# A change to a kernel

A Trainium2 kernel in raw Bass. Each change is traced through the code before it is run; then its result is given, and at the end why.

## The inputs

From the reference program:

~~~python
D_MODEL = 1024
BATCH = 1
SEQ = 256
DEPTH = 2
EPS = 1e-6
CONV_WIDTH = 4
LRU_WIDTH = D_MODEL // 2
LRU_BLOCKS = 8
LRU_BLOCK = LRU_WIDTH // LRU_BLOCKS
LRU_C = 8.0
ATT_HEAD_DIM = 64
ATT_Q_HEADS = (D_MODEL // 2) // ATT_HEAD_DIM
ATT_KV_HEADS = 2
ATT_GROUPS = ATT_Q_HEADS // ATT_KV_HEADS
ATT_Q_WIDTH = ATT_Q_HEADS * ATT_HEAD_DIM
ATT_KV_WIDTH = ATT_KV_HEADS * ATT_HEAD_DIM
WINDOW = 128
ROPE_THETA = 10000.0
EVEN_IN_COLS = 2 * LRU_WIDTH + ATT_Q_WIDTH + 2 * ATT_KV_WIDTH
EVEN_MIX_WIDTH = LRU_WIDTH + ATT_Q_WIDTH
D_FF_DENSE = 2816
GDN_HEADS = 8
GDN_HEAD_DIM = 128
GDN_WIDTH = GDN_HEADS * GDN_HEAD_DIM
GDN_CHUNK = 64
ODD_IN_COLS = 4 * GDN_WIDTH + 2 * GDN_HEADS
N_EXPERTS = 8
TOP_K = 2
D_FF_EXPERT = 3584
N_EVEN = (DEPTH + 1) // 2
N_ODD = DEPTH // 2
HEAD_DIM = 64
N_HEADS = D_MODEL // HEAD_DIM
HEADS_A = (N_HEADS * 3) // 8
HEADS_B = N_HEADS // 4
HEADS_C = N_HEADS - HEADS_A - HEADS_B
D_A = HEADS_A * HEAD_DIM
D_B = HEADS_B * HEAD_DIM
CONV_A_WIDTH = 31
def setup_inputs(seed=0):
    out = dict(first_inputs(seed))
    for name, value in second_inputs(seed + 1).items():
        if name != "x":
            out[name + "_2"] = value
    return out
def setup_inputs(seed=0):
    import zlib
    import numpy as np
    out = dict(_drawn_inputs(seed))
    spreads = {}
    factors = {'e_k_norm': 7.249}
    for name, (base, spread) in spreads.items():
        noise = np.random.default_rng([zlib.crc32(name.encode()), seed]).standard_normal(out[name].shape)
        drawn = base * np.exp(spread * noise) if base else spread * noise
        out[name] = jnp.asarray(drawn.astype(out[name].dtype))
    for name, factor in factors.items():
        out[name] = (out[name] * factor).astype(out[name].dtype)
    return out
~~~

## The kernel

This version passes the check below. Parts that the changes do not touch are left out, as marked.

~~~python
from contextlib import ExitStack
import numpy as np
# ... lines 3 to 8 stand in the diff
AX = mybir.AxisListType
P = 128
SEQ, D = 256, 1024
NT = SEQ // P
KT = D // P
HALF = 512
# ... lines 15 to 17 left out
LT = LRU // P
CONV = 4
HQ, HKV, DH = 8, 2, 64
HK = HQ + HKV
LRU_C = 8.0
NEG = -1e30
# ... lines 24 to 29 stand in the diff
FC = 512
NC = FE // FC
DA, DB, DC = 384, 256, 384
AT = DA // P
TAPS_A, TAPS_C = 31, 3
HB = 4
LAYERS2 = 2
def columns(items):
    at, where = 0, {}
    for name, width in items:
        where[name] = (at, at + width)
        at += width
    return where, at
# ... lines 43 to 46 left out
SMALL_COLS, SMALL_W = columns([
    ("g0", KT), ("g1", KT), ("g2", KT), ("g3", KT),
# ... lines 49 to 53 left out
SMALL2_COLS, SMALL2_W = columns([
    ("g0", KT), ("g1", KT), ("g2", KT), ("conv_a_w", AT * TAPS_A), ("conv_a_b", AT),
# ... lines 56 to 72 left out
def place(nc, ctx, w):
    m = Place()
    def sb(name, width, dt=F32):
        return ctx.enter_context(nc.sbuf_tensor(name, [P, width], dt))
    def cut(t, at, *dims):
        n = 1
        for d in dims:
            n *= d
        ap = t[:, at:at + n]
        if len(dims) == 2:
            return ap.rearrange("p (a b) -> p a b", b=dims[1])
        if len(dims) == 3:
            return ap.rearrange("p (a b c) -> p a b c", b=dims[1], c=dims[2])
        return ap
    m.w = w
    m.sig = Signals(nc, ctx)
    m.ps = [ctx.enter_context(nc.psum_tensor(f"bank{i}", [P, HALF], F32)) for i in range(8)]
    m.mslot = [sb(f"mslot{i}", KT * HALF) for i in range(4)]
    m.res = cut(sb("res", NT * D), 0, NT, D)
    m.xn = cut(sb("xn", NT * D), 0, NT, D)
    m.xT = cut(sb("xT", KT * SEQ), 0, KT, SEQ)
    consts = sb("consts", CONST_W)
    small = sb("small", SMALL_W)
    small2 = sb("small2", LAYERS2 * SMALL2_W)
    m.consts, m.small, m.small2 = consts, small, small2
    m.c = {n: consts[:, a:b] for n, (a, b) in CONST_COLS.items()}
    m.s = {n: small[:, a:b] for n, (a, b) in SMALL_COLS.items()}
    m.s2 = [{n: small2[:, l * SMALL2_W + a:l * SMALL2_W + b] for n, (a, b) in SMALL2_COLS.items()}
            for l in range(LAYERS2)]
    stats = sb("stats", 32)
    m.ss, m.ms, m.sd, m.rstd = stats[:, 0:2], stats[:, 2:4], stats[:, 4:6], stats[:, 6:8]
    tiny = sb("tiny", 400)
# ... lines 105 to 117 stand in the diff
    e_in, e_out, o_in, o_out = w["e_w_in"][0], w["e_w_out"][0], w["o_w_in"][0], w["o_w_out"][0]
    out = [cols(e_in, 0, 512), cols(e_in, 512, 1024), cols(e_in, 1024, 1536), cols(e_in, 1536, 1792)]
    out += [cols(e_out, 0, 512), cols(e_out, 512, 1024)]
    out += [cols(o_in, 512 * i, 512 * i + 512) for i in range(8)]
    out += [cols(o_out, 0, 512), cols(o_out, 512, 1024)]
    for l in range(LAYERS2):
        w_in, w_out, at = w["w_in_2"][l], w["w_out_2"][l], 0
        for width in (DA, DA, 2 * DB, DC, DC, DC):
            out.append(cols(w_in, at, at + width))
            at += width
        out += [cols(w_out, 0, 512), cols(w_out, 512, 1024)]
    return out
B_EVEN, B_ODD, B_SECOND = 0, 6, 16
# ... lines 131 to 134 left out
    if i >= 4:
        block_used(sp, m, i - 4)
    if i >= B_SECOND and i < B_SECOND + 4:
        sp.wait_ge(m.sig["r_end"], 1)
    sp.dma_start(mblock(m, i), m.blocks[i][0]).then_inc(m.sig[f"m_in{i % 4}"], 16)
def block_used(eng, m, i):
# ... lines 141 to 169 stand in the diff
        dve.wait_ge(s["small_in"], 16)
    else:
        dve.drain()
    dve.tensor_tensor_reduce(m.xn[:, 0, :], m.res[:, 0, :], m.res[:, 0, :], 1.0, 0.0, ALU.mult, ALU.add,
                             m.ss[:, 0:1])
    dve.drain()
    dve.wait_ge(s["n_ss"], u + 1)
    dve.tensor_scalar(m.ms, m.ss, 1.0 / D, EPS, ALU.mult, ALU.add).then_inc(s["n_ms"], 1)
    dve.wait_ge(s["n_std"], u + 1)
    dve.reciprocal(m.rstd, m.sd).then_inc(s["n_rstd"], 1)
# ... lines 180 to 192 stand in the diff
        act.wait_ge(s["small_in"], 16)
    else:
        act.wait_ge(s["res_ready"], u)
    act.activation(m.xn[:, 1, :], m.res[:, 1, :], ACT.Square, accum_out=m.ss[:, 1:2]).then_inc(s["n_ss"], 1)
    act.wait_ge(s["n_ms"], u + 1)
    act.activation(m.sd, m.ms, ACT.Sqrt).then_inc(s["n_std"], 1)
# ... lines 199 to 204 stand in the diff
        for k in (2 * b, 2 * b + 1):
            act.activation(m.xT[:, k, :], m.ps[b][:, (k % 2) * SEQ:(k % 2 + 1) * SEQ], ACT.Copy,
                           scale=gain[:, k:k + 1]).then_inc(s["n_xT_a"], 1)
def norm_pe(pe, m, u):
    s = m.sig
    if u == 0:
        pe.wait_ge(s["const_in"], 16)
    pe.wait_ge(s["n_xn_d"], u + 1)
    pe.wait_ge(s["n_xn_a"], u + 1)
    for b in range(4):
        for k in (2 * b, 2 * b + 1):
            for t in range(NT):
# ... lines 217 to 224 stand in the diff
        block_in(pe, m, i + half)
        for t in range(NT):
            for k in range(KT):
                last = pe.matmul(m.ps[4 + 2 * t + half][:, :], yT[:, k, t * P:(t + 1) * P],
                                 mblock(m, i + half)[:, k, :], start=(k == 0), stop=(k == KT - 1))
            if t == NT - 1:
                last.then_inc(s[f"m_used{(i + half) % 4}"], 1)
            else:
                last.then_inc(s["o_done"], 1)
def out_dve(dve, m, i, n, scale=1.0):
    s = m.sig
    for half in range(2):
        for t in range(NT):
            if t == NT - 1:
                block_used(dve, m, i + half)
            else:
                dve.wait_ge(s["o_done"], 2 * n + half + 1)
            r = m.res[:, t, half * HALF:(half + 1) * HALF]
            last = dve.tensor_tensor(r, m.ps[4 + 2 * t + half][:, :], r, ALU.add)
# ... lines 244 to 274 stand in the diff
    gate(1)
    down(0, first=True)
    up(1)
    with pe.Fori(2, NU) as u:
        gate(u)
# ... lines 280 to 303 stand in the diff
            r = m.res[:, t, half * HALF:(half + 1) * HALF]
            last = dve.scalar_tensor_tensor(r, m.ps[4 + 2 * t + half][:, :], scale, r, ALU.mult, ALU.add)
    last.then_inc(s["res_ready"], 1)
def softplus_head(dve, x, neg, mag):
    dve.tensor_scalar(neg, x, -1.0, None, ALU.mult)
    dve.drain()
# ... lines 310 to 330 left out
def steps(names):
    value, seen = {}, []
    for i, name in enumerate(names.split()):
        seen.append(name)
# ... lines 335 to 338 left out
def even_mem(m):
    e = Place()
    e.xc, e.gl, e.rg, e.gi = (m.scr(i * 1024, LT, SEQ) for i in range(4))
    e.aa, e.th, e.hh = (m.scr(i * 1024, LT, SEQ) for i in range(4, 7))
# ... lines 343 to 355 left out
    e.pT1 = m.xT.rearrange("p k t -> p (k t)").rearrange("p (n h q) -> p n h q", n=2, h=HQ)
# ... lines 357 to 360 left out
def even_pe(pe, m):
    s, e, c = m.sig, even_mem(m), m.c
    for i, bank in ((0, 0), (1, 2)):
        block_in(pe, m, i)
        for j in range(LT):
            for k in range(KT):
                last = pe.matmul(m.ps[bank + j // 2][:, (j % 2) * SEQ:(j % 2 + 1) * SEQ],
                                 mblock(m, i)[:, k, j * P:(j + 1) * P], m.xT[:, k, :],
                                 start=(k == 0), stop=(k == KT - 1))
        last.then_inc(s[f"m_used{i}"], 1)
    for i in (2, 3):
        block_in(pe, m, i)
        width = m.blocks[i][1]
        for t in range(NT):
            for k in range(KT):
                last = pe.matmul(m.ps[2 * i + t][:, 0:width], m.xT[:, k, t * P:(t + 1) * P],
# ... lines 377 to 380 left out
    for bank, name, done in ((0, "w_a", "e_r"), (2, "w_i", "e_i")):
        for j in range(LT):
            last = pe.matmul(m.ps[bank + j // 2][:, (j % 2) * SEQ:(j % 2 + 1) * SEQ],
                             m.s[name][:, j * P:(j + 1) * P], e.xc[:, j, :], start=True, stop=True)
        last.then_inc(s[done], 1)
# ... lines 386 to 394 left out
    def score(n, h, bank, at):
        rows = slice((h % 2) * DH, (h % 2 + 1) * DH)
        return pe.matmul(m.ps[bank][:, at:at + (n + 1) * P], e.qT[rows, h // 2, n * P:(n + 1) * P],
                         e.kT[rows, h // (HQ // HKV), 0:(n + 1) * P], start=True, stop=True)
    for h in range(HQ):
        last = score(0, h, 4 + h % 2, (h // 2) * P)
    last.then_inc(s["e_sc"], 1)
    for h in range(4):
        last = score(1, h, 6 + h % 2, (h // 2) * 2 * P)
# ... lines 404 to 406 left out
        last = score(1, h, 4 + h % 2, (h // 2 - 2) * 2 * P)
# ... lines 408 to 410 left out
        last = pe.transpose(m.ps[4 + h // 4][:, (h % 4) * P:(h % 4 + 1) * P], e.p0[:, h, :], c["ident"])
        if h % 4 == 3:
            last.then_inc(s["e_pT"], 1)
    for n in range(2):
        for h in range(HQ):
            bank = (6, 7, 0, 1)[2 * n + h // 4]
            last = pe.transpose(m.ps[bank][:, (h % 4) * P:(h % 4 + 1) * P], e.p1[:, h, n * P:(n + 1) * P], c["ident"])
# ... lines 418 to 433 left out
def even_act(act, m):
    s, e = m.sig, even_mem(m)
    act.wait_ge(s["e_dve"], E_DVE["lamabs", 1])
    act.activation(e.lexp, e.lmag, ACT.Exp, scale=-1.0).then_inc(s["e_act"], 1)
# ... lines 438 to 443 left out
    for bank, out, bias, wait in ((0, e.rg, "b_a", "e_r"), (2, e.gi, "b_i", "e_i")):
        act.wait_ge(s[wait], 1)
        for j in range(LT):
            act.activation(out[:, j, :], m.ps[bank + j // 2][:, (j % 2) * SEQ:(j % 2 + 1) * SEQ], ACT.Sigmoid,
                           bias=m.s[bias][:, j:j + 1]).then_inc(s["e_act"], 1)
    act.wait_ge(s["e_qkT"], 1)
    for t in range(NT):
        act.activation(e.qT[:, :, t * P:(t + 1) * P], m.ps[4 + t][:, :].rearrange("p (a t) -> p a t", a=4),
                       ACT.Copy).then_inc(s["e_act"], 1)
    act.wait_ge(s["e_dve"], E_DVE["L", 1])
    act.activation(e.aa, e.rg, ACT.Exp).then_inc(s["e_act"], 1)
    act.activation(e.th, e.rg, ACT.Tanh, scale=-1.0).then_inc(s["e_act"], 1)
    act.wait_ge(s["e_dve"], E_DVE["u2", 1])
    act.activation(e.th, e.hh, ACT.Sqrt).then_inc(s["e_act"], 1)
# ... lines 458 to 465 left out
    for i, bank in ((1, 4), (3, 6), (5, 0)):
        act.wait_ge(s["e_pT"], i)
        out = e.pT0[:, 0:4, :] if i == 1 else e.pT1[:, i // 4, 0:4, :]
        act.activation(out, m.ps[bank][:, :].rearrange("p (a t) -> p a t", a=4), ACT.Copy).then_inc(s["e_act"], 1)
    act.wait_ge(s["e_o"], 1)
    act.activation(e.yT[:, LT:KT, 0:P], m.ps[2][:, :].rearrange("p (a t) -> p a t", a=4),
                   ACT.Copy).then_inc(s["e_act"], 1)
def even_dve(dve, m):
# ... lines 474 to 494 left out
    for t in range(NT):
        dve.tensor_copy(e.q10[:, t, 0:HALF], m.ps[4 + t][:, :])
        dve.tensor_copy(e.q10[:, t, HALF:HK * DH], m.ps[6 + t][:, 0:P])
# ... lines 498 to 512 left out
    for t in range(NT):
# ... lines 514 to 516 left out
        for a, op in ((0, ALU.subtract), (1, ALU.add)):
# ... lines 518 to 522 left out
        k = e.qr[:, t, HALF:HK * DH].rearrange("p (h d) -> p h d", h=HKV)
        last = dve.tensor_copy(e.kd[:, t].rearrange("p h (a d) -> p h a d", a=2), bc(k, 2, 2))
# ... lines 525 to 536 left out
    for half in range(2):
        dve.wait_ge(s["e_sc"], 2 + half)
        for b in range(2):
            bank = (6, 4)[half] + b
            dve.scalar_tensor_tensor(p1[:, b, 2 * half:2 * half + 2], m.ps[bank][:, :].rearrange("p (a k) -> p a k", a=2),
# ... lines 542 to 548 left out
    dve.tensor_tensor(e.es, sm["sinks"], e.mx, ALU.subtract)
# ... lines 550 to 552 left out
    dve.tensor_tensor(e.hh, e.aa, e.aa, ALU.mult)
    dve.tensor_tensor(e.gi, e.gi, e.xc, ALU.mult)
    dve.drain()
    dve.scalar_tensor_tensor(e.hh, e.hh, 1.0, e.th, ALU.add, ALU.mult).then_inc(s["e_dve"], 1)
# ... lines 557 to 559 left out
    for j in range(LT):
        dve.tensor_tensor_scan(e.hh[:, j, :], e.aa[:, j, :], e.gi[:, j, :], 0.0, ALU.mult, ALU.add)
    dve.drain()
    dve.tensor_tensor(e.yT[:, 0:LT, :], e.hh, e.gl, ALU.mult).then_inc(s["e_dve"], 1)
# ... lines 564 to 571 left out
    for i, bank in ((2, 5), (4, 7), (6, 1)):
        dve.wait_ge(s["e_pT"], i)
        out = e.pT0[:, 4:8, :] if i == 2 else e.pT1[:, i // 2 - 2, 4:8, :]
        dve.tensor_copy(out, m.ps[bank][:, :].rearrange("p (a t) -> p a t", a=4)).then_inc(s["e_dve"], 1)
# ... lines 576 to 578 left out
def odd_mem(m):
# ... lines 580 to 583 left out
    o.K, o.BK, o.Q, o.QD, o.BGK, o.BV, o.KD, o.knT, o.bkT, o.qnT, o.qdT, o.dec, o.gb, o.TT, o.S = buf[:15]
# ... lines 585 to 587 left out
    o.sg = m.xT.rearrange("p k t -> p (k t)").rearrange("p (t d) -> p t d", t=NT)
    names = "x neg mag ex z z2 p sp ea eb beta g eG ekd ss sd r oss osd orr".split()
    o.v = {n: m.tiny(16 * i, 16) for i, n in enumerate(names)}
# ... lines 591 to 593 left out
def heads4(bank):
    return bank[:, :].rearrange("p (h e) -> p h e", h=4)
def odd_pe(pe, m):
    s, o, c = m.sig, odd_mem(m), m.c
    w_ab = m.s["w_ab"].rearrange("p (k n) -> p k n", k=KT)
    for t in range(NT):
        for k in range(KT):
            last = pe.matmul(m.ps[0][:, t * 16:(t + 1) * 16], m.xT[:, k, t * P:(t + 1) * P], w_ab[:, k, :],
                             start=(k == 0), stop=(k == KT - 1))
    last.then_inc(s["d_ab"], 1)
    for b in range(6):
# ... lines 605 to 608 left out
        for j in range(4):
            for k in range(KT):
                last = pe.matmul(m.ps[2 + 2 * (b % 2) + j // 2][:, (j % 2) * SEQ:(j % 2 + 1) * SEQ],
                                 mblock(m, i)[:, k, j * P:(j + 1) * P], m.xT[:, k, :],
# ... lines 613 to 619 left out
    for half in range(2):
        i = B_ODD + 6 + half
        block_in(pe, m, i)
        for t in range(NT):
            for k in range(KT):
                last = pe.matmul(m.ps[((6, 7), (0, 1))[half][t]][:, :], m.xT[:, k, t * P:(t + 1) * P],
                                 mblock(m, i)[:, k, :], start=(k == 0), stop=(k == KT - 1))
        last.then_inc(s[f"m_used{i % 4}"], 1)
    for t in range(NT):
# ... lines 629 to 641 left out
        for part, bank in ((0, 4), (1, 6), (2, 0)):
            for h in range(GH):
                last = pe.transpose(m.ps[bank + h // 4][:, (h % 4) * P:(h % 4 + 1) * P],
# ... lines 645 to 648 left out
        if t == 1:
            pe.wait_ge(s["d_pool"], 2)
            back.append((o.QD, 2))
        for src, bank in back:
            for h in range(GH):
                last = pe.transpose(m.ps[bank + h // 4][:, (h % 4) * P:(h % 4 + 1) * P], src[:, h, :], c["ident"])
# ... lines 655 to 657 left out
        for rhs, bank in ((o.bkT, 4), (o.qnT, 6)):
            for h in range(GH):
                last = pe.matmul(m.ps[bank + h // 4][:, (h % 4) * P:(h % 4 + 1) * P], o.knT[:, h, :], rhs[:, h, :],
# ... lines 661 to 667 left out
        for k in range(1, NLEV):
# ... lines 669 to 679 left out
            for g in range(2):
                pe.wait_ge(s["d_Yc"], n + g + 1)
                for h in range(4 * g, 4 * g + 4):
                    cols = slice((h % 4) * P, (h % 4 + 1) * P)
                    if k < NLEV - 1:
                        pe.matmul(m.ps[2 + g][:, cols], o.TT[:, h, :], o.Y[:, h, :], start=True, stop=True)
                    last = pe.matmul(m.ps[4 + g][:, cols], o.Y[:, h, :], o.TT[:, h, :], start=True, stop=True)
# ... lines 687 to 705 left out
        for h in range(GH):
            cols = slice((h % 4) * P, (h % 4 + 1) * P)
            if t == 1:
                pe.matmul(m.ps[2 + h // 4][:, cols], o.qdT[:, h, :], o.S[:, h, :], start=True, stop=False)
            last = pe.matmul(m.ps[2 + h // 4][:, cols], o.AT[:, h, :], o.U[:, h, :], start=(t == 0), stop=True)
# ... lines 711 to 725 left out
def odd_pool(pool, m):
    s, o, v = m.sig, odd_mem(m), odd_mem(m).v
    for t in range(NT):
        pool.wait_ge(s["d_tok"], t + 1)
        pool.wait_ge(s["d_eG"], 1)
        th = slice(t * GH, (t + 1) * GH)
# ... lines 732 to 743 left out
def odd_norm_act(act, m, o, t):
    act.wait_ge(m.sig["d_oss"], t + 1)
    th = slice(t * GH, (t + 1) * GH)
    act.activation(o.v["osd"][:, th], o.v["oss"][:, th], ACT.Sqrt).then_inc(m.sig["d_osd"], 1)
def odd_act(act, m):
    s, o, v = m.sig, odd_mem(m), odd_mem(m).v
    act.wait_ge(s["d_gabs"], 1)
    act.activation(v["ex"], v["mag"], ACT.Exp, scale=-1.0)
    act.activation(v["ea"], m.s["a_log"], ACT.Exp)
    act.activation(v["eb"].rearrange("p (t h) -> p t h", t=NT), o.ab.rearrange("p (t n) -> p t n", t=NT)[:, :, GH:16],
                   ACT.Exp, scale=-1.0)
# ... lines 755 to 759 left out
    for half in range(2):
        block_used(act, m, B_ODD + 6 + half)
    for half in range(2):
        for t in range(NT):
            act.activation(o.sg[:, t, half * HALF:(half + 1) * HALF], m.ps[((6, 7), (0, 1))[half][t]][:, :], ACT.Silu)
# ... lines 765 to 769 left out
    for t in range(NT):
# ... lines 771 to 773 left out
        for g in range(2):
            act.activation(o.Q[:, 4 * g:4 * g + 4, :], heads4(m.ps[4 + g]), ACT.Copy).then_inc(s["d_Qa"], 1)
        act.wait_ge(s["d_ms"], t + 1)
        act.activation(v["sd"], v["ss"], ACT.Sqrt).then_inc(s["d_sd"], 1)
        for i, (out, bank) in enumerate(((o.knT, 4), (o.qnT, 0))):
            act.wait_ge(s["d_tr2"], 3 * t + 1 + 2 * i)
            for g in range(2):
                last = act.activation(out[:, 4 * g:4 * g + 4, :], heads4(m.ps[bank + g]), ACT.Copy)
            last.then_inc(s["d_tr2a"], 1)
        for g in range(2):
            act.wait_ge(s["d_T0p"], 2 * t + g + 1)
            act.activation(o.T[:, 4 * g:4 * g + 4, :], heads4(m.ps[g]), ACT.Copy).then_inc(s["d_T0a"], 1)
        for k in range(1, NLEV):
            n = 2 * ((NLEV - 1) * t + k - 1)
            for g in range(2):
                act.wait_ge(s["d_Y"], n + g + 1)
                act.activation(o.Y[:, 4 * g:4 * g + 4, :], heads4(m.ps[g]), ACT.Copy).then_inc(s["d_Yc"], 1)
# ... lines 791 to 793 left out
        for g in range(2):
            last = act.activation(o.U[:, 4 * g:4 * g + 4, :], heads4(m.ps[g]), ACT.Copy)
        last.then_inc(s["d_Ua"], 1)
        if t == 1:
            act.wait_ge(s["d_W"], 1)
            for g in range(2):
                last = act.activation(o.WT[:, 4 * g:4 * g + 4, :], heads4(m.ps[6 + g]), ACT.Copy)
            last.then_inc(s["d_Wa"], 1)
        act.wait_ge(s["d_O"], t + 1)
        for g in range(2):
            last = act.activation(o.o[:, t, 4 * g:4 * g + 4, :], heads4(m.ps[2 + g]), ACT.Copy)
        last.then_inc(s["d_oev"], 1)
        if t == 0:
            act.wait_ge(s["d_S"], 1)
            for g in range(2):
                last = act.activation(o.S[:, 4 * g:4 * g + 4, :], heads4(m.ps[4 + g]), ACT.Copy)
            last.then_inc(s["d_Sa"], 1)
    odd_norm_act(act, m, o, 1)
    for t in range(NT):
        act.wait_ge(s["d_otr"], t + 1)
        act.activation(o.yT[:, 0:4, t * P:(t + 1) * P], heads4(m.ps[4 * (1 - t)]), ACT.Copy).then_inc(s["d_ota"], 1)
def odd_dve(dve, m):
# ... lines 816 to 833 left out
    for b in range(6):
# ... lines 835 to 846 left out
        if b == 3:
# ... lines 848 to 850 left out
            dve.tensor_tensor(o.G[:, 16:32], o.G[:, 16:32], o.G[:, 0:16], ALU.subtract).then_inc(s["d_Gs"], 1)
            dve.tensor_copy(o.gb, bc(th("g", 0), 2, P)).then_inc(s["d_gb"], 1)
    for t in range(NT):
# ... lines 854 to 893 left out
        for i, (out, bank) in enumerate(((o.LT, 4), (o.AT, 6))):
# ... lines 895 to 897 left out
            for g in range(2):
                last = dve.tensor_tensor(out[:, 4 * g:4 * g + 4, :], heads4(m.ps[bank + g]),
# ... lines 900 to 905 left out
        dve.tensor_tensor(o.TT, bc(c["ident"], 1, GH), o.TT, ALU.subtract).then_inc(s["d_T0"], 1)
        for k in range(1, NLEV):
            n = 2 * ((NLEV - 1) * t + k - 1)
            for g in range(2):
                dve.wait_ge(s["d_Z"], n + g + 1)
                hs = slice(4 * g, 4 * g + 4)
                if k < NLEV - 1:
                    dve.tensor_tensor(o.T[:, hs, :], o.T[:, hs, :], heads4(m.ps[2 + g]), ALU.subtract)
                dve.tensor_tensor(o.TT[:, hs, :], o.TT[:, hs, :], heads4(m.ps[4 + g]), ALU.subtract)
# ... lines 915 to 921 left out
        else:
            dve.wait_ge(s["d_WS"], 1)
            dve.wait_ge(s["d_Ua"], 2)
            for g in range(2):
                hs = slice(4 * g, 4 * g + 4)
                last = dve.tensor_tensor(o.U[:, hs, :], o.U[:, hs, :], heads4(m.ps[4 + g]), ALU.subtract)
# ... lines 928 to 933 left out
def odd_norm_dve(dve, m, o, t):
    s, x = m.sig, o.o[:, t]
    th = slice(t * GH, (t + 1) * GH)
# ... lines 937 to 950 left out
def moe_mem(m):
# ... lines 952 to 956 left out
    r.silu = m.scr(1792, FC)
    r.h = m.scr(2304, FC)
    r.hT = m.scr(2816, FC // P, P)
    r.y = m.scr(3328, D)
# ... lines 961 to 963 left out
    at = [0]
    def tiny(n):
        at[0] += n
        return m.tiny(at[0] - n, n)
    te = lambda ap: ap.rearrange("p (t e) -> p t e", t=NT)
    r.lg, r.eq, r.sel1, r.sel2, r.sel, r.lg2, r.gate, r.rk1 = (te(tiny(NT * NE)) for _ in range(8))
# ... lines 970 to 974 left out
def moe_load(sp, m):
# ... lines 976 to 979 left out
    def gate_up(q, e, c):
        sp.wait_ge(s["r_gdone"], q * NC + c + 1)
        sp.dma_start(r.wg, wg[bass.ds(e, 1), :, :, bass.ds(c * FC, FC)].rearrange("e p k f -> p (e k) f")).then_inc(s["r_gin"], 16)
        sp.wait_ge(s["r_udone"], q * NC + c + 1)
        sp.dma_start(r.wu, wu[bass.ds(e, 1), :, :, bass.ds(c * FC, FC)].rearrange("e p k f -> p (e k) f")).then_inc(s["r_uin"], 16)
    def down(q, e, c, slot, used):
        sp.wait_ge(s["r_ddone"], used)
        sp.dma_start(r.wd[slot], wd[bass.ds(e, 1), :, bass.ds(c * (FC // P), FC // P), :]
                     .rearrange("e p k n -> p (e k) n")).then_inc(s[f"r_din{slot}"], 16)
    def expert(q, e):
        gate_up(q, e, 0)
        gate_up(q, e, 1)
        down(q, e, 0, 0, q * NC + 1)
        gate_up(q, e, 2)
        down(q, e, 1, 1, q * NC + 1)
        with sp.Fori(1, 3) as j:
            gate_up(q, e, 2 * j + 1)
            down(q, e, 2 * j, 0, q * NC + 2 * j)
            gate_up(q, e, 2 * j + 2)
            down(q, e, 2 * j + 1, 1, q * NC + 2 * j + 1)
        down(q, e, NC - 1, 0, q * NC + NC - 1)
    sp.wait_ge(s["r_q"], 1)
    rounds = sp.value_load(m.q_int[0:1, 1:2], min_val=1, max_val=2)
    with sp.Fori(0, rounds) as n:
        with sp.Fori(0, NE) as e:
            expert(n * NE + e, e)
def moe_steps(eng, m):
    eng.wait_ge(m.sig["r_q"], 1)
    return eng.value_load(m.q_int[0:1, 0:1], min_val=NE, max_val=2 * NE)
def moe_pe(pe, m):
    s, r, c = m.sig, moe_mem(m), m.c
    router = m.s["router"].rearrange("p (k e) -> p k e", k=KT)
    for t in range(NT):
        for k in range(KT):
            last = pe.matmul(m.ps[0][:, t * NE:(t + 1) * NE], m.xT[:, k, t * P:(t + 1) * P], router[:, k, :],
# ... lines 1015 to 1032 left out
    def inner(bank, w, arrived, done, i):
        pe.wait_ge(s[arrived], i * 16 + 16)
        for k in range(KT):
            last = pe.matmul(m.ps[bank][:, :], r.xgT[:, k, :], w[:, k, :], start=(k == 0), stop=(k == KT - 1))
        last.then_inc(s[done], 1)
# ... lines 1038 to 1042 left out
    def down(i, slot, uses, first=False, final=False):
        pe.wait_ge(s["r_hTd"], i + 1)
        pe.wait_ge(s[f"r_din{slot}"], uses * 16)
        for k in range(FC // P):
            for half in range(2):
                last = pe.matmul(m.ps[3 + half][:, :], r.hT[:, k, :], r.wd[slot][:, k, half * HALF:(half + 1) * HALF],
                                 start=first and k == 0, stop=final and k == FC // P - 1)
        last.then_inc(s["r_ddone"], 1)
    def chunk(i, slot, uses, first=False):
        pe.wait_ge(s["r_silu"], i)
        inner(0, r.wg, "r_gin", "r_gdone", i)
        turn(i - 1)
        inner(1, r.wu, "r_uin", "r_udone", i)
        down(i - 1, slot, uses, first=first)
    gather(0)
    with pe.Fori(0, steps) as q:
# ... lines 1059 to 1061 left out
        inner(0, r.wg, "r_gin", "r_gdone", i)
        inner(1, r.wu, "r_uin", "r_udone", i)
# ... lines 1064 to 1067 left out
        chunk(i + 1, 0, q * 4 + 1, first=True)
        chunk(i + 2, 1, q * 3 + 1)
        with pe.Fori(1, 3) as j:
# ... lines 1071 to 1073 left out
        down(i + NC - 1, 0, q * 4 + 4, final=True)
# ... lines 1075 to 1078 left out
        for t in range(NT):
            for half in range(2):
                pe.matmul(m.ps[(5, 6, 7, 2)[2 * t + half]][:, :], r.ohT[:, t * P:(t + 1) * P],
                          r.y[:, half * HALF:(half + 1) * HALF], start=True, stop=True).then_inc(s["r_scat"], 1)
    pe.drain().then_inc(s["r_end"], 1)
def moe_act(act, m):
# ... lines 1085 to 1088 left out
    def gathered(n):
        act.wait_ge(s["r_gath"], n + 1)
        for k in range(4):
            last = act.activation(r.xgT[:, k, :], m.ps[0][:, k * P:(k + 1) * P], ACT.Copy, scale=m.s["g3"][:, k:k + 1])
        last.then_inc(s["r_xga"], 1)
    def silu(i):
        act.wait_ge(s["r_gdone"], i + 2)
        act.wait_ge(s["r_h"], i + 1)
        act.activation(r.silu, m.ps[0][:, :], ACT.Silu).then_inc(s["r_silu"], 1)
    gathered(0)
    with act.Fori(0, steps) as q:
        silu(q * NC)
        act.wait_ge(s["r_ohT"], q + 1)
        act.activation(r.ohT, m.ps[7][:, 0:SEQ], ACT.Copy).then_inc(s["r_ohTa"], 1)
        with act.Fori(1, NC) as c:
            silu(q * NC + c)
        act.wait_ge(s["r_ddone"], q * NC + NC + 1)
        act.activation(r.y[:, 0:HALF], m.ps[3][:, :], ACT.Copy).then_inc(s["r_ya"], 1)
        gathered(q + 1)
def moe_dve(dve, m):
# ... lines 1109 to 1128 left out
    dve.tensor_tensor(r.ex, r.m2, r.m1, ALU.subtract).then_inc(s["r_e"], 1)
# ... lines 1130 to 1139 left out
    dve.tensor_tensor(r.gate, r.sel1, r.sel2, ALU.add)
# ... lines 1141 to 1145 left out
    for n in range(2):
        cols = slice(n * NE, (n + 1) * NE)
        dve.tensor_scalar(r.rank[:, :, cols], r.rk1, -1.0 - n * P, None, ALU.add)
        dve.tensor_copy(r.gates[:, :, cols], r.gate)
# ... lines 1150 to 1158 left out
    def one_hot(n):
        for t in range(NT):
            rank, gate = r.rank[:, t, bass.ds(n, 1)], r.gates[:, t, bass.ds(n, 1)]
            dve.tensor_scalar(r.oh[:, t, :], c["iota"], rank, None, ALU.is_equal)
            dve.tensor_scalar(r.ohg[:, t, :], c["iota"], rank, gate, ALU.is_equal, ALU.mult)
# ... lines 1164 to 1170 left out
    def hidden(i):
        dve.wait_ge(s["r_udone"], i + 2)
        dve.wait_ge(s["r_silu"], i + 1)
        dve.tensor_tensor(r.h, r.silu, m.ps[1][:, :], ALU.mult).then_inc(s["r_h"], 1)
    def turned(i):
        dve.wait_ge(s["r_hT"], i + 1)
        dve.tensor_copy(r.hT, m.ps[2][:, :].rearrange("p (j t) -> p j t", j=FC // P)).then_inc(s["r_hTd"], 1)
# ... lines 1178 to 1180 left out
    with dve.Fori(0, steps) as q:
        hidden(q * NC)
        with dve.Fori(1, NC) as ch:
            turned(q * NC + ch - 1)
            hidden(q * NC + ch)
# ... lines 1186 to 1189 left out
        dve.tensor_copy(r.y[:, HALF:D], m.ps[4][:, :]).then_inc(s["r_yd"], 1)
        gathered(q + 1)
        for t in range(NT):
            for half in range(2):
                dve.wait_ge(s["r_scat"], q * 4 + 2 * t + half + 1)
                x = m.res[:, t, half * HALF:(half + 1) * HALF]
                last = dve.tensor_tensor(x, x, m.ps[(5, 6, 7, 2)[2 * t + half]][:, :], ALU.add)
# ... lines 1197 to 1199 left out
def second_mem(m):
# ... lines 1201 to 1208 left out
    c.xh = m.scr(8080, NT, DA)
# ... lines 1210 to 1217 left out
def two_banks(m, bank, x, i):
    if i == 0:
        return m.ps[bank][:, :].rearrange("p (a t) -> p a t", a=2), x[:, 0:2, :]
    return m.ps[bank + 1][:, 0:SEQ], x[:, 2, :]
def second_pe(pe, m, l):
    s, c, base = m.sig, second_mem(m), B_SECOND + 8 * l
    def project(j, bank):
        block_in(pe, m, base + j)
        for a in range(AT):
            for k in range(KT):
                last = pe.matmul(m.ps[bank + a // 2][:, (a % 2) * SEQ:(a % 2 + 1) * SEQ],
                                 mblock(m, base + j)[:, k, a * P:(a + 1) * P], m.xT[:, k, :],
# ... lines 1230 to 1234 left out
    for t in range(NT):
        for k in range(KT):
            last = pe.matmul(m.ps[4 + t][:, :], m.xT[:, k, t * P:(t + 1) * P], mblock(m, base + 2)[:, k, :],
# ... lines 1238 to 1244 left out
    for t in range(NT):
        for h in range(HB):
            at = t * DB + h * 64
            last = pe.matmul(m.ps[4][:, at:at + 64], c.ws[:, h, :], c.v[:, t, h * 64:(h + 1) * 64],
# ... lines 1249 to 1251 left out
    for j in range(DB // P):
        for t in range(NT):
            at = j * SEQ + t * P
            last = pe.transpose(m.ps[5][:, at:at + P], c.y[:, t, j * P:(j + 1) * P], m.c["ident"])
# ... lines 1256 to 1262 left out
    for t in range(NT):
        pe.wait_ge(s["c_xh"], 2 * l + t + 1)
        for a in range(AT):
            last = pe.transpose(m.ps[2 + t][:, a * P:(a + 1) * P], c.xh[:, t, a * P:(a + 1) * P], m.c["ident"])
# ... lines 1267 to 1271 left out
def second_act(act, m, l):
# ... lines 1273 to 1276 left out
        last = act.activation(dst, src, ACT.Sigmoid)
# ... lines 1278 to 1280 left out
        last = act.activation(c.g[:, t, :], m.ps[4 + t][:, :], ACT.Gelu_apprx_tanh)
    last.then_inc(s["c_gb"], 1)
    for j, bank, out in ((3, 6, c.cbs), (4, 0, c.ccs), (5, 2, c.cxs)):
        block_used(act, m, base + j)
        for i in range(2):
            src, dst = two_banks(m, bank, out, i)
            last = act.activation(dst, src, ACT.Copy)
# ... lines 1288 to 1292 left out
    act.activation(c.mixT[:, AT:AT + 2, :], m.ps[5][:, :].rearrange("p (j t) -> p j t", j=2),
                   ACT.Copy).then_inc(s["c_ybT"], 1)
    act.wait_ge(s["c_ms"], 2 * l + 2)
    act.activation(c.sd[:, 2:4], c.var[:, 2:4], ACT.Sqrt).then_inc(s["c_sd"], 1)
    for t in range(NT):
        act.wait_ge(s["c_tr2"], 2 * l + t + 1)
        for a in range(AT):
            last = act.activation(c.mixT[:, a, t * P:(t + 1) * P], m.ps[2 + t][:, a * P:(a + 1) * P], ACT.Silu,
                                  scale=p["ln_a_g"][:, a:a + 1], bias=p["ln_a_b"][:, a:a + 1])
    last.then_inc(s["c_ya"], 1)
def second_dve(dve, m, l):
# ... lines 1304 to 1346 left out
    for t in range(NT):
        dve.tensor_scalar(c.xh[:, t, :], m.ps[t][:, 0:DA], c.mv[2 + t][:, 0:1], c.r[:, 2 + t:3 + t],
                          ALU.subtract, ALU.mult).then_inc(s["c_xh"], 1)
# ... lines 1350 to 1361 left out
def second_gate_scale(dve, m, c, l, p):
# ... lines 1363 to 1365 left out
    for t in range(NT):
        dve.tensor_scalar(c.v[:, t, :], c.g[:, t, DB:2 * DB], c.mv[t][:, 0:1], c.r[:, t:t + 1],
                          ALU.subtract, ALU.mult)
# ... lines 1369 to 1384 left out
            pool.tensor_tensor(c.zacc, c.zacc, c.zt, ALU.add)
            pool.drain()
    pool.tensor_tensor(c.mixT[:, AT + 2:KT, :], c.zacc, c.cbs, ALU.mult).then_inc(s["c_yc"], 1)
NAMES = [
    "x", "e_w_in", "e_w_out", "e_ffn_w_gate", "e_ffn_w_up", "e_ffn_w_down", "o_w_in", "o_w_out",
    "o_moe_w_gate", "o_moe_w_up", "o_moe_w_down", "ffn1_w_gate_2", "ffn1_w_up_2", "ffn1_w_down_2",
# ... lines 1391 to 1396 stand in the diff
        m.blocks = mix_blocks(w)
        s = m.sig
        gain2 = [[m.s2[l][f"g{i}"] for i in range(3)] for l in range(LAYERS2)]
        block = ctx.enter_context(nc.Block())
        @block.sync
        def _(sp):
# ... lines 1403 to 1420 left out
            if STAGES >= 5:
                for l in range(LAYERS2):
                    first = B_SECOND + 8 * l
                    def ahead(first=first):
                        for i in range(first, first + 4):
                            load_block(sp, m, i)
                    ffn_load(sp, m, 1 + 2 * l, w["ffn1_w_gate_2"][l], w["ffn1_w_up_2"][l], w["ffn1_w_down_2"][l], ahead)
                    for i in range(first + 4, first + 8):
# ... lines 1429 to 1432 left out
                sp.dma_start(final_gain(m), w["final"]).then_inc(s["final_in"], 16)
# ... lines 1434 to 1457 left out
                    norm_pe(pe, m, 5 + 3 * l)
                    second_pe(pe, m, l)
                    norm_pe(pe, m, 6 + 3 * l)
                    ffn_pe(pe, m, 2 + 2 * l)
        @block.scalar
        def _(act):
# ... lines 1464 to 1470 stand in the diff
                odd_act(act, m)
            if STAGES >= 4:
                norm_act(act, m, 3, m.s["g3"])
# ... lines 1474 to 1484 stand in the diff
        def _(dve):
# ... lines 1486 to 1492 stand in the diff
                odd_dve(dve, m)
            if STAGES >= 4:
                norm_dve(dve, m, 3, m.s["g3"])
                moe_dve(dve, m)
# ... lines 1497 to 1507 stand in the diff
                dve.wait_ge(s["n_xn_a"], 11)
                for t in range(NT):
                    last = dve.tensor_tensor(m.xn[:, t, :], m.xn[:, t, :], final_gain(m), ALU.mult)
                dve.drain().then_inc(s["out_ready"], 1)
        @block.gpsimd
        def _(pool):
# ... lines 1514 to 1518 left out
def final_gain(m):
    return m.xT.rearrange("p k t -> p (k t)")[:, 0:D]
def constants():
    i = np.arange(P)
    f = np.float32
    half = DH // 2
    inv = (f(10000.0) ** (-np.arange(half, dtype=f) / f(half))).astype(f)
    ang = np.arange(SEQ, dtype=f)[:, None] * inv[None, :]
    turn = lambda a: a.astype(f).reshape(NT, P, half).transpose(1, 0, 2).reshape(P, NT * half)
    level = []
    for k in range(NLEV):
        level.append((((i[None, :] >> k) & 1) == 1) & ((i[:, None] >> k) == (i[None, :] >> k) - 1))
    q, k = i[:, None] + P, np.arange(2 * P)[None, :]
    parts = {
# ... lines 1533 to 1543 left out
    return np.concatenate([parts[n] for n in CONST_COLS], 1).astype(f)
# ... lines 1545 to 1550 left out
def block_diagonal(a):
    out = np.zeros((P, LT, P), a.dtype)
    for h in range(a.shape[0]):
        r = slice((h % 2) * 64, (h % 2 + 1) * 64)
        out[r, h // 2, r] = a[h]
    return out.reshape(P, LT * P)
def kernel(**inputs):
# ... lines 1558 to 1560 left out
    parts = {
        "g0": by_partition(a["ln_mix"][0]), "g1": by_partition(a["ln_ffn"][0]),
# ... lines 1563 to 1575 left out
    small = np.concatenate([parts[n] for n in SMALL_COLS], 1)
    small2 = []
    for l in range(LAYERS2):
        parts = {
            "g0": by_partition(a["ffn1_norm_2"][l]), "g1": by_partition(a["mix_norm_2"][l]),
# ... lines 1581 to 1587 left out
        small2.append(np.concatenate([parts[n] for n in SMALL2_COLS], 1))
# ... lines 1589 to 1591 left out
    arrays["final"] = np.ascontiguousarray(rows(a["final_norm_2"]))
    arrays["consts"] = np.ascontiguousarray(constants())
    nc = bacc.Bacc("TRN2", target_bir_lowering=False, num_devices=1)
    w = {n: nc.dram_tensor(f"in_{n}", v.shape, F32, kind="ExternalInput").ap() for n, v in arrays.items()}
    out = nc.dram_tensor("out_x", (1, SEQ, D), F32, kind="ExternalOutput").ap()
# ... lines 1597 to 1599 left out
~~~

## The check

Each version is built for the chip and then run in the instruction-level simulator with its race detector on. The run must end, and the outputs must be finite and agree with the reference within bounds. A version can fail by a data race, a semaphore race, a deadlock, NaN or inf, wrong values, a read of memory that it has not written, or a refusal by the build. The simulator fills memory that was never written with NaN and refuses most reads of bytes that still belong to an earlier tile.

## Change 1, to the kernel above

~~~diff
--- before.py
+++ after.py
@@ -3,6 +3,7 @@
 import concourse.bass as bass
 from concourse import mybir
 F32 = mybir.dt.float32
+F32R = mybir.dt.float32r
 I32 = mybir.dt.int32
 ALU = mybir.AluOpType
 ACT = mybir.ActivationFunctionType
@@ -24,6 +25,7 @@
 DFF = 2816
 FU = 256
 NU = DFF // FU
+PIECE = KT * FU
 GH = 8
 NLEV = 7
 NE, FE = 8, 3584
@@ -105,13 +107,20 @@
     m.tiny = lambda i, n: tiny[:, i:i + n]
     m.q_int = sb("q_int", 2, I32)
     R = 23600
-    scratch = sb("scratch", R)
-    m.scr = lambda at, *dims: cut(scratch, at, *dims)
-    f0 = R - 3 * KT * FU
-    m.fslot = [cut(scratch, f0 + i * KT * FU, KT, FU) for i in range(2)]
-    m.fslot.append(cut(scratch, f0 + 2 * KT * FU, FU // P, D))
-    m.f_limit = f0
+    with nc.sbuf_tensor("scratch", [P, R], F32) as scratch:
+        m.scr = lambda at, *dims: cut(scratch, at, *dims)
+    f0 = R - 3 * PIECE
+    m.splits = {u: i for i, u in enumerate((1, 4, 6, 7, 9))}
+    m.fslot = [m.scr(f0 + i * PIECE, PIECE) for i in range(3)]
+    m.whi = [sb(f"weights_hi{i}", PIECE, F32R) for i in range(3)]
+    m.wlo = [sb(f"weights_lo{i}", PIECE, F32R) for i in range(3)]
+    m.xh, m.xl = cut(sb("x_hi", KT * SEQ, F32R), 0, KT, SEQ), cut(sb("x_lo", KT * SEQ, F32R), 0, KT, SEQ)
+    m.hh, m.hl = sb("hidden_hi", HALF, F32R), sb("hidden_lo", HALF, F32R)
     return m
+def split_product(pe, out, stationary, moving, start, stop):
+    pe.matmul(out, stationary[0], moving[0], start=start, stop=False)
+    pe.matmul(out, stationary[0], moving[1], start=False, stop=False)
+    return pe.matmul(out, stationary[1], moving[0], start=False, stop=stop)
 def mix_blocks(w):
     def cols(t, a, b):
         return t[:, a:b].rearrange("(k p) n -> p k n", p=P), b - a
@@ -141,29 +150,47 @@
     eng.wait_ge(m.sig[f"m_used{i % 4}"], i // 4 + 1)
 def block_in(pe, m, i):
     pe.wait_ge(m.sig[f"m_in{i % 4}"], 16 * (i // 4 + 1))
+def ffn_piece(kind, u):
+    if isinstance(u, int) and u == 0 and kind != "down":
+        return {"gate": 0, "up": 1}[kind]
+    if isinstance(u, int) and u == NU - 1 and kind == "down":
+        return 3 * NU - 1
+    return 3 * u + {"gate": -1, "down": 3, "up": 1}[kind]
+KINDS = {"gate": 0, "up": 1, "down": 2}
 def ffn_load(sp, m, v, w_gate, w_up, w_down, between):
+    s = m.sig
     g = w_gate.rearrange("(k p) f -> p k f", p=P)
     up = w_up.rearrange("(k p) f -> p k f", p=P)
     dn = w_down.rearrange("(k p) n -> p k n", p=P)
-    at = v * NU
+    inner = lambda i: m.fslot[i].rearrange("p (k f) -> p k f", k=KT)
+    def free(kind, u):
+        if isinstance(u, int) and u == 0:
+            if v > 0:
+                sp.wait_ge(s["f_lo"], 3 * NU * (v - 1) + ffn_piece(kind, NU - 1) + 1)
+        elif isinstance(u, int):
+            sp.wait_ge(s["f_lo"], 3 * NU * v + ffn_piece(kind, u - 1) + 1)
+        elif kind == "down":
+            sp.wait_ge(s["f_lo"], 3 * NU * v + 3 * u + 1)
+        else:
+            sp.wait_ge(s["f_lo"], 3 * NU * v + 3 * u - {"gate": 3, "up": 1}[kind])
     def gate_up(u):
-        if not (v == 0 and isinstance(u, int) and u == 0):
-            sp.wait_ge(m.sig["f_gdone"], u + at)
-        sp.dma_start(m.fslot[0], g[:, :, bass.ds(u * FU, FU)]).then_inc(m.sig["f_gin"], 16)
-        if not (v == 0 and isinstance(u, int) and u == 0):
-            sp.wait_ge(m.sig["f_udone"], u + at)
-        sp.dma_start(m.fslot[1], up[:, :, bass.ds(u * FU, FU)]).then_inc(m.sig["f_uin"], 16)
+        free("gate", u)
+        sp.dma_start(inner(0), g[:, :, bass.ds(u * FU, FU)]).then_inc(s["f_gin"], 16)
+        free("up", u)
+        sp.dma_start(inner(1), up[:, :, bass.ds(u * FU, FU)]).then_inc(s["f_uin"], 16)
     def down(u):
-        if not (v == 0 and isinstance(u, int) and u == 0):
-            sp.wait_ge(m.sig["f_ddone"], u + at)
-        sp.dma_start(m.fslot[2], dn[:, bass.ds(u * (FU // P), FU // P), :]).then_inc(m.sig["f_din"], 16)
+        free("down", u)
+        sp.dma_start(m.fslot[2].rearrange("p (k n) -> p k n", n=D),
+                     dn[:, bass.ds(u * (FU // P), FU // P), :]).then_inc(s["f_din"], 16)
     gate_up(0)
     down(0)
     between()
-    with sp.Fori(1, NU) as u:
+    gate_up(1)
+    down(1)
+    with sp.Fori(2, NU) as u:
         gate_up(u)
         down(u)
-def norm_dve(dve, m, u, gain):
+def norm_dve(dve, m, u, gain, split=None):
     s = m.sig
     if u == 0:
         dve.wait_ge(s["x_in"], 16)
@@ -180,13 +207,21 @@
     dve.drain()
     dve.tensor_scalar(m.xn[:, 0, :], m.res[:, 0, :], m.rstd[:, 0:1], None, ALU.mult).then_inc(s["n_xn_d"], 1)
     if gain is None:
+        return
+    if split is not None:
+        split()
+        for k in range(KT):
+            dve.wait_ge(s["n_xh"], KT * m.splits[u] + k + 1)
+            last = dve.scalar_tensor_tensor(m.xl[:, k, :], m.ps[k // 2][:, (k % 2) * SEQ:(k % 2 + 1) * SEQ],
+                                            gain[:, k:k + 1], m.xh[:, k, :], ALU.mult, ALU.subtract)
+        last.then_inc(s["n_xl"], 1)
         return
     for b in (0, 2):
         dve.wait_ge(s["n_tr"], 4 * u + b + 1)
         for k in (2 * b, 2 * b + 1):
             dve.tensor_scalar(m.xT[:, k, :], m.ps[b][:, (k % 2) * SEQ:(k % 2 + 1) * SEQ], gain[:, k:k + 1],
                               None, ALU.mult).then_inc(s["n_xT_d"], 1)
-def norm_act(act, m, u, gain):
+def norm_act(act, m, u, gain, split=None):
     s = m.sig
     if u == 0:
         act.wait_ge(s["x_in"], 16)
@@ -199,6 +234,13 @@
     act.wait_ge(s["n_rstd"], u + 1)
     act.activation(m.xn[:, 1, :], m.res[:, 1, :], ACT.Copy, scale=m.rstd[:, 1:2]).then_inc(s["n_xn_a"], 1)
     if gain is None:
+        return
+    if split is not None:
+        split()
+        for k in range(KT):
+            act.wait_ge(s["n_tr"], 4 * u + k // 2 + 1)
+            act.activation(m.xh[:, k, :], m.ps[k // 2][:, (k % 2) * SEQ:(k % 2 + 1) * SEQ], ACT.Copy,
+                           scale=gain[:, k:k + 1]).then_inc(s["n_xh"], 1)
         return
     for b in (1, 3):
         act.wait_ge(s["n_tr"], 4 * u + b + 1)
@@ -217,8 +259,12 @@
                 at = (k % 2) * SEQ + t * P
                 last = pe.transpose(m.ps[b][:, at:at + P], m.xn[:, t, k * P:(k + 1) * P], m.c["ident"])
         last.then_inc(s["n_tr"], 1)
-    pe.wait_ge(s["n_xT_d"], 4 * u + 4)
-    pe.wait_ge(s["n_xT_a"], 4 * u + 4)
+    if u in m.splits:
+        pe.wait_ge(s["n_xl"], m.splits[u] + 1)
+    else:
+        n = u - sum(i < u for i in m.splits)
+        pe.wait_ge(s["n_xT_d"], 4 * n + 4)
+        pe.wait_ge(s["n_xT_a"], 4 * n + 4)
 def out_pe(pe, m, i, yT):
     s = m.sig
     for half in range(2):
@@ -244,31 +290,41 @@
     last.then_inc(s["res_ready"], 1)
 def ffn_pe(pe, m, v):
     s, at = m.sig, v * NU
-    hT = m.scr(0, FU // P, SEQ)
-    def inner(u, slot, bank, arrived, done):
-        pe.wait_ge(s[arrived], (u + at) * 16 + 16)
+    def parts(kind, n):
+        i = KINDS[kind]
+        return [t[i][:, :].rearrange("p (k n) -> p k n", n=n) for t in (m.whi, m.wlo)]
+    def split_in(kind, u):
+        pe.wait_ge(s["f_lo"], 3 * at + ffn_piece(kind, u) + 1)
+    def inner(kind, bank, done):
+        hi, lo = parts(kind, FU)
         for j in range(FU // P):
+            cols = slice(j * P, (j + 1) * P)
             for k in range(KT):
-                last = pe.matmul(m.ps[bank][:, j * SEQ:(j + 1) * SEQ], m.fslot[slot][:, k, j * P:(j + 1) * P],
-                                 m.xT[:, k, :], start=(k == 0), stop=(k == KT - 1))
+                last = split_product(pe, m.ps[bank][:, j * SEQ:(j + 1) * SEQ], (hi[:, k, cols], lo[:, k, cols]),
+                                     (m.xh[:, k, :], m.xl[:, k, :]), start=(k == 0), stop=(k == KT - 1))
         last.then_inc(s[done], 1)
     def gate(u):
+        split_in("gate", u)
         if not (v == 0 and isinstance(u, int) and u == 0):
             pe.wait_ge(s["f_silu"], u + at)
-        inner(u, 0, 0, "f_gin", "f_gdone")
+        inner("gate", 0, "f_gdone")
     def up(u):
+        split_in("up", u)
         if not (v == 0 and isinstance(u, int) and u == 0):
             pe.wait_ge(s["f_h"], u + at)
-        inner(u, 1, 1, "f_uin", "f_udone")
+        inner("up", 1, "f_udone")
     def down(u, first=False, final=False):
-        pe.wait_ge(s["f_din"], (u + at) * 16 + 16)
+        split_in("down", NU - 1 if final else u)
         pe.wait_ge(s["f_h"], u + at + 1)
+        hi, lo = parts("down", D)
+        hh, hl = (t[:, :].rearrange("p (k t) -> p k t", t=SEQ) for t in (m.hh, m.hl))
         for k in range(FU // P):
             for t in range(NT):
                 for half in range(2):
-                    last = pe.matmul(m.ps[4 + 2 * t + half][:, :], hT[:, k, t * P:(t + 1) * P],
-                                     m.fslot[2][:, k, half * HALF:(half + 1) * HALF],
-                                     start=first and k == 0, stop=final and k == FU // P - 1)
+                    cols, tok = slice(half * HALF, (half + 1) * HALF), slice(t * P, (t + 1) * P)
+                    last = split_product(pe, m.ps[4 + 2 * t + half][:, :], (hh[:, k, tok], hl[:, k, tok]),
+                                         (hi[:, k, cols], lo[:, k, cols]),
+                                         start=first and k == 0, stop=final and k == FU // P - 1)
         last.then_inc(s["f_ddone"], 1)
     gate(0)
     up(0)
@@ -280,24 +336,64 @@
         down(u - 1)
         up(u)
     down(NU - 1, final=True)
+def ffn_parts_free(eng, m, v, kind, u):
+    if not (v == 0 and isinstance(u, int) and u == 0):
+        eng.wait_ge(m.sig[f"f_{kind[0]}done"], u + v * NU)
+def ffn_hi(act, m, v, kind, u):
+    i, at = KINDS[kind], v * NU
+    act.wait_ge(m.sig[f"f_{kind[0]}in"], (u + at) * 16 + 16)
+    ffn_parts_free(act, m, v, kind, u)
+    act.activation(m.whi[i][:, :], m.fslot[i], ACT.Copy).then_inc(m.sig["f_hi"], 1)
+def ffn_lo(dve, m, v, kind, u):
+    i, at = KINDS[kind], v * NU
+    dve.wait_ge(m.sig["f_hi"], 3 * at + ffn_piece(kind, u) + 1)
+    ffn_parts_free(dve, m, v, kind, u)
+    dve.tensor_tensor(m.wlo[i][:, :], m.fslot[i], m.whi[i][:, :], ALU.subtract).then_inc(m.sig["f_lo"], 1)
 def ffn_act(act, m, v):
     s, at = m.sig, v * NU
-    silu = m.scr(HALF, HALF)
+    silu = ffn_silu(m)
     def one(u):
         act.wait_ge(s["f_gdone"], u + at + 1)
         if not (v == 0 and isinstance(u, int) and u == 0):
             act.wait_ge(s["f_h"], u + at)
         act.activation(silu, m.ps[0][:, :], ACT.Silu).then_inc(s["f_silu"], 1)
     one(0)
-    with act.Fori(1, NU) as u:
+    ffn_hi(act, m, v, "gate", 1)
+    ffn_hi(act, m, v, "down", 0)
+    ffn_hi(act, m, v, "up", 1)
+    with act.Fori(1, NU - 1) as u:
         one(u)
+        ffn_hi(act, m, v, "gate", u + 1)
+        ffn_hi(act, m, v, "down", u)
+        ffn_hi(act, m, v, "up", u + 1)
+    one(NU - 1)
+    ffn_hi(act, m, v, "down", NU - 1)
+def ffn_silu(m):
+    return m.xT.rearrange("p k t -> p (k t)")[:, 0:HALF]
 def ffn_dve(dve, m, v, scale):
     s, at = m.sig, v * NU
-    silu, h = m.scr(HALF, HALF), m.scr(0, HALF)
-    with dve.Fori(0, NU) as u:
+    silu, h = ffn_silu(m), m.xT.rearrange("p k t -> p (k t)")[:, HALF:2 * HALF]
+    def hidden(u):
         dve.wait_ge(s["f_udone"], u + at + 1)
         dve.wait_ge(s["f_silu"], u + at + 1)
-        dve.tensor_tensor(h, m.ps[1][:, :], silu, ALU.mult).then_inc(s["f_h"], 1)
+        dve.tensor_tensor(h, m.ps[1][:, :], silu, ALU.mult)
+        if not (v == 0 and isinstance(u, int) and u == 0):
+            dve.wait_ge(s["f_ddone"], u + at)
+        dve.drain()
+        dve.tensor_copy(m.hh[:, :], h)
+        dve.drain()
+        dve.tensor_tensor(m.hl[:, :], h, m.hh[:, :], ALU.subtract).then_inc(s["f_h"], 1)
+    ffn_lo(dve, m, v, "gate", 1)
+    ffn_lo(dve, m, v, "down", 0)
+    hidden(0)
+    ffn_lo(dve, m, v, "up", 1)
+    with dve.Fori(1, NU - 1) as u:
+        ffn_lo(dve, m, v, "gate", u + 1)
+        ffn_lo(dve, m, v, "down", u)
+        hidden(u)
+        ffn_lo(dve, m, v, "up", u + 1)
+    ffn_lo(dve, m, v, "down", NU - 1)
+    hidden(NU - 1)
     dve.wait_ge(s["f_ddone"], at + NU)
     for t in range(NT):
         for half in range(2):
@@ -1391,6 +1487,12 @@
     "w_in_2", "w_out_2", "ffn2_w_gate_2", "ffn2_w_up_2", "ffn2_w_down_2",
 ]
 STAGES = 99
+def start_hi(act, m, v):
+    ffn_hi(act, m, v, "gate", 0)
+    ffn_hi(act, m, v, "up", 0)
+def start_lo(dve, m, v):
+    ffn_lo(dve, m, v, "gate", 0)
+    ffn_lo(dve, m, v, "up", 0)
 def build(nc, w, out):
     with ExitStack() as ctx:
         m = place(nc, ctx, w)
@@ -1464,7 +1566,7 @@
             norm_act(act, m, 0, m.s["g0"])
             even_act(act, m)
             if STAGES >= 2:
-                norm_act(act, m, 1, m.s["g1"])
+                norm_act(act, m, 1, m.s["g1"], lambda: start_hi(act, m, 0))
                 ffn_act(act, m, 0)
             if STAGES >= 3:
                 norm_act(act, m, 2, m.s["g2"])
@@ -1474,11 +1576,11 @@
                 moe_act(act, m)
             if STAGES >= 5:
                 for l in range(LAYERS2):
-                    norm_act(act, m, 4 + 3 * l, gain2[l][0])
+                    norm_act(act, m, 4 + 3 * l, gain2[l][0], lambda: start_hi(act, m, 1 + 2 * l))
                     ffn_act(act, m, 1 + 2 * l)
                     norm_act(act, m, 5 + 3 * l, gain2[l][1])
                     second_act(act, m, l)
-                    norm_act(act, m, 6 + 3 * l, gain2[l][2])
+                    norm_act(act, m, 6 + 3 * l, gain2[l][2], lambda: start_hi(act, m, 2 + 2 * l))
                     ffn_act(act, m, 2 + 2 * l)
                 norm_act(act, m, 10, None)
         @block.vector
@@ -1486,7 +1588,7 @@
             norm_dve(dve, m, 0, m.s["g0"])
             even_dve(dve, m)
             if STAGES >= 2:
-                norm_dve(dve, m, 1, m.s["g1"])
+                norm_dve(dve, m, 1, m.s["g1"], lambda: start_lo(dve, m, 0))
                 ffn_dve(dve, m, 0, 1.0)
             if STAGES >= 3:
                 norm_dve(dve, m, 2, m.s["g2"])
@@ -1497,11 +1599,11 @@
             if STAGES >= 5:
                 dve.wait_ge(s["small2_in"], 16)
                 for l in range(LAYERS2):
-                    norm_dve(dve, m, 4 + 3 * l, gain2[l][0])
+                    norm_dve(dve, m, 4 + 3 * l, gain2[l][0], lambda: start_lo(dve, m, 1 + 2 * l))
                     ffn_dve(dve, m, 1 + 2 * l, 0.5)
                     norm_dve(dve, m, 5 + 3 * l, gain2[l][1])
                     second_dve(dve, m, l)
-                    norm_dve(dve, m, 6 + 3 * l, gain2[l][2])
+                    norm_dve(dve, m, 6 + 3 * l, gain2[l][2], lambda: start_lo(dve, m, 2 + 2 * l))
                     ffn_dve(dve, m, 2 + 2 * l, 0.5)
                 norm_dve(dve, m, 10, None)
                 dve.wait_ge(s["final_in"], 16)
~~~

### Trace

**Step 1. The hunks in order.**
- Constants: `F32R`; `PIECE = KT * FU` = 2048 words.
- `place`: `scratch` is opened in a `with` that closes at once. `whi`, `wlo`, `xh`, `xl`, `hh`, `hl` (F32R) are allocated after it. `m.splits` is new and `m.f_limit` goes.
- `split_product`: three matmuls per product.
- `ffn_piece` and `ffn_load`: slot frees move from `f_gdone`/`f_udone`/`f_ddone` to `f_lo`; trip 1 is unrolled.
- `norm_dve`, `norm_act`, `norm_pe`: a split path with `n_xh`, `n_xl` on banks 0 to 3; `n_xT_*` counts are renumbered.
- `ffn_pe`: operands are the split parts.
- `ffn_hi`, `ffn_lo`: new pieces with `f_hi`, `f_lo`.
- `ffn_act`, `ffn_dve`: silu and h move to `xT[0:512]` and `xT[512:1024]`; `hidden` writes `hh`, `hl`.
- `start_hi`, `start_lo`: piece 0 inside the norm, for v = 0 to 4.

**Step 2. Do the new tensors land on live bytes?** The freed scratch holds 23600 words and f0 = 23600 − 6144 = 17456. New words: `whi` 6144, `wlo` 6144, `xh` and `xl` 4096, `hh` and `hl` 1024. The sum is 17408, below 17456. Laid from scratch's base they end 48 words (192 bytes) before `fslot`. They alias earlier phases' scratch, and peak space does not grow. That placement assumes the allocator reuses the closed range, which the code plainly intends. The body of `Signals` and any other use of `f_limit` are not printed.

**Step 3. Can the aliasing race with a previous phase?** `start_hi` runs after `act.wait_ge(s["res_ready"], u)` in `norm_act`. `res_ready` comes from DVE after the output matmuls, so that phase's scratch consumers have finished. `ffn_lo` follows `f_hi`. In the other direction, FFN's last DVE additions wait `f_ddone >= at + NU`, and the next norm follows `res_ready`. Visible SP loads go to `mslot` or `fslot`, and the final gain to `xT`; the MoE ones wait on `r_q`. Odd, MoE and second layouts are partly unseen.

**Step 4. Piece numbering, NU = 11.** ACT order is gate0, up0, gate1, down0, up1, then gate u+1, down u, up u+1 for u = 1..9, then down10. The indices are 0, 1, 2, 3, 4; at u = 1 they are 5, 6, 7; at u = 9 they are 29, 30, 31; the last is 32. `ffn_piece` gives gate 3u−1, down 3u+3, up 3u+1, and 3*11−1 = 32 for down10. DVE uses the same order. PE's last call passes `NU - 1` as an integer, so it waits 33, and each v adds 33. The counts agree.

**Step 5. Slot reuse in `ffn_load`.** Symbolic gate u needs gate u−1 read: 3(u−1)−1+1 = 3u−3. Up gives 3u−1 and down 3u+1. At u = 2 these are 3, 5, 7, matching indices 2, 4, 6. At u = 10 they are 27, 29, 31, matching gate9 = 26, up9 = 28, down9 = 30. For v > 0 and u = 0 the integer branch waits the last piece of v−1: 30, 32, 33. `f_lo` follows `f_hi`, so both readers of the slot are finished.

**Step 6. Is there a wait cycle?** In the norm, `start_hi` needs the first gate and up loads, which need only the preceding FFN's `f_lo`.
- First trip: PE gate0 gives `f_gdone` 1, ACT writes silu, hi gate1 and hi down0 follow. PE up0 gives `f_udone` 1, letting hi up1 proceed. DVE makes lo gate1, lo down0, hidden(0), lo up1.
- Middle, u = 5: ACT one(5) needs gate5 and `f_h >= 5`, from hidden(4). Down5 parts need `f_ddone >= 5`, from PE down(4), whose parts were made the trip before. Hidden(5) needs up(5), whose parts ended that trip too.
- Last: one(10) needs gate10, split at u = 9; down10 parts need `f_ddone >= 10`; hidden(10) then releases PE down(10).
SP's load of down2 needs only down1's split, which needs gate2, already issued. Every chain points backwards.

**Step 7. Are parts overwritten while PE reads them?** `ffn_parts_free` waits `f_gdone`, `f_udone` or `f_ddone >= u + v*NU` before either half is rewritten. For `hh`, hidden(u) waits `f_ddone >= u + at` before `tensor_copy(m.hh...)`; hidden(0) with v = 0 has no earlier reader. Drains stand between multiply, copy and subtract. The `f_h` increment is on the last instruction, after bank 1 and silu are consumed.

**Step 8. Norm counters.** Split norms are u = 1, 4, 6, 7, 9, ordinals 0 to 4. `n_xh` reaches 8 per ordinal; DVE waits 8*ordinal + k + 1, and PE waits `n_xl` ordinal + 1. For u = 2, n = 1 gives 8; for u = 8, n = 4 gives 20, five unsplit norms of four each. `n_tr` still grows by 4 per norm with a PE part. Correct.

**Step 9. Banks 0 to 3 in the split norm.** ACT finishes k = 0 in bank 0, increments `n_xh`, and starts k = 1 in bank 0 while DVE reads k = 0 there. The Trainium skill's PSUM page states that ACT and DVE reads of one bank and quadrant collide on hardware, even read against read. This is a real exposure on the chip. Neither access writes, so it is no memory-ordering conflict; whether the simulator charges a read-read pair is not shown. It remains open.

**Step 10. Matmul groups and values.** The first of three products carries `start`, only the last carries `stop`. In `inner`, region j = 0 is finished before j = 1 clears the bank's bits, as the PSUM page's rule requires. `down` opens four separate banks at k = 0. The product omits only lo*lo, so accuracy stays near fp32. Both operands of each matmul are F32R and written by ACT or DVE with F32R outputs. `xl` is ps*gain − `xh`, correctly signed.

**Step 11. Silu and h in `xT`.** FFN's matmuls no longer read `xT`. Silu u waits `f_h >= u`. The next norm's ACT write into `xT[512:1024]` follows `res_ready`, so h has been read. The final gain DMA also targets `xT[:, 0:1024]`. Its guard lies in lines left out. If that guard is on the last up product, hidden(10) would still be using those bytes; if on `f_ddone` or `res_ready`, it is safe because down(10) waits `f_h`. The printed lines do not decide this.

**Step 12. Weighing.** Numbering, waits and overlay close in the printed code. No certain fault appears. The riskiest new access is h in the final-gain bytes, with its closing line unseen; for the overlay, `act.wait_ge(s["res_ready"], u)` closes it. Next come the shared-bank reads. The forecast is a pass, with a data race as the main alternative.

Verdict before the run: it passes the check (chance of passing: 64 in 100).

### Result

The version failed with a data race.

~~~text
PsumBankConflict: PSUM bank conflict (core 0): DVE READ(bank0) and the earlier Activation READ(bank0) both use PSUM bank 0, partitions 0-31, and nothing orders them: the earlier instruction is Activation instruction #52 and engine DVE is only synchronized with Activation instructions through #51.
Prior Instruction I-4638 : ACT Activation wait:S[n_tr]>=5 out=[dt.float32r@x_hi_set+256:[[2048, 128], [1, 256]]] in=[dt.float32@bank0_set+256:[[512, 128], [1, 256]], 0, dt.float32@small_set+9:[[2192, 128], [1, 1]], 0] func=ActivationFunctionType.Copy  update:S[n_xh]++1
Current Instruction I-5521 : DVE TensorScalarPtr wait:S[n_xh]>=1 out=[dt.float32r@x_lo_set:[[2048, 128], [1, 256]]] in=[dt.float32@bank0_set:[[512, 128], [1, 256]], dt.float32@small_set+8:[[2192, 128], [1, 1]], dt.float32r@x_hi_set:[[2048, 128], [1, 256]]] op0=AluOpType.mult reverse0=False op1=AluOpType.subtract reverse1=False apply_transpose=False is_tensor_scalar_addr=False is_scalar_tensor_tensor=True is_tensor_tensor_scan=False negate_second_output=False 
~~~

## Trying a fix

Step 9 found this: Activation instruction #52 is `x_hi_set+256`, k = 1 in bank 0, while DVE's k = 0 read waits only `n_xh` >= 1, synchronized through #51. The wait must count both of the bank's `n_xh` increments; even k in all four banks has the same gap.

~~~diff
--- before.py
+++ after.py
@@ -212,5 +212,5 @@
         split()
         for k in range(KT):
-            dve.wait_ge(s["n_xh"], KT * m.splits[u] + k + 1)
+            dve.wait_ge(s["n_xh"], KT * m.splits[u] + 2 * (k // 2) + 2)
             last = dve.scalar_tensor_tensor(m.xl[:, k, :], m.ps[k // 2][:, (k % 2) * SEQ:(k % 2 + 1) * SEQ],
                                             gain[:, k:k + 1], m.xh[:, k, :], ALU.mult, ALU.subtract)
~~~

DVE now waits 2, 2, 4, 4, 6, 6, 8, 8 above the ordinal's base, so ACT has left a bank before DVE enters it. ACT reaches 8 without waiting for `n_xl`, so no cycle arises, and PE still waits for `n_xl` before reusing banks 0 to 3. The remaining risk is a later fault now uncovered, chiefly the final gain's load over h in `xT`, whose guard is not printed. Chance of passing: 73 in 100.

The patched version passed the check.

The passing run confirms that DVE's reads of banks 0 to 3 are now ordered behind both of ACT's reads of the same bank; the patched version was not run on a chip. The patch cures the fault and keeps the whole change. It gives up only the overlap of DVE's even k with ACT's odd k in one bank. The forecast's worry about the final gain's load rested on a left-out guard, and no such fault showed.

## Why change 1 failed

The deciding rule, in the Trainium skill's PSUM page and in the message, is that two engines may not access one bank and quadrant together, reads included. In the norm before the change, DVE took banks 0 and 2 and ACT banks 1 and 3 for the writes of `xT`, so the two engines shared none there. The page measures wrong data and `PSUM_COLLISION` for overlapping ACT and DVE reads, so a run on a chip would likely go wrong too.

The trace in hindsight. Step 9 found the exact pair and then discounted it: "Neither access writes, so it is no memory-ordering conflict; whether the simulator charges a read-read pair is not shown. It remains open." The stated check does not say how it treats two reads, but the result counts this PSUM bank conflict as a data race, and the PSUM page names read against read. With the rule in hand, the pair was a fault and not an open point.

Step 12's "No certain fault appears" is therefore false, and it ranked these reads below h in the final-gain bytes. The patch does not change that placement of h, and the patched version passed the check, though this says nothing about a chip. Step 8 recounted `n_xh` correctly but tested only totals, not which bank each count frees. Other recounted numbers hold: 17408 words against 17456 in step 2, the `f_lo` waits 3, 5, 7 and 27, 29, 31 in step 5, and `n_xT` 20 in step 8.

To carry over. When two engines access the same PSUM bank and quadrant in a pipeline, compare the granularity of the semaphore with that bank and quadrant, not with the slice: a per-slice signal lets the first engine's next access meet the second engine's there, and even read against read is a conflict.
